# A change to a kernel

A Trainium2 kernel in raw Bass. Each change is traced through the code before it is run; then its result is given, and at the end why.

## The inputs

From the reference program:

~~~python
D_MODEL = 1024
BATCH = 1
SEQ = 512
DEPTH = 2
CHUNK = 64
Q_BLOCK = 128
CONV_K = 4
EPS = 1e-6
GLA_HEADS = 4
GLA_DK = 64
GLA_DV = 128
GLA_QK = GLA_HEADS * GLA_DK
GLA_WIDTH = GLA_HEADS * GLA_DV
GLA_GATE_RANK = 16
GLA_GATE_TEMP = 16.0
DIFF_HEADS = 4
DIFF_DH = 64
DIFF_DV = 2 * DIFF_DH
DIFF_QK = DIFF_HEADS * 2 * DIFF_DH
DIFF_WIDTH = DIFF_HEADS * DIFF_DV
MIX_WIDTH = GLA_WIDTH + DIFF_WIDTH
GLA_CONV_WIDTH = 2 * GLA_QK + GLA_WIDTH
SPLIT_SIZES = (GLA_QK, GLA_QK, GLA_WIDTH, GLA_GATE_RANK, GLA_WIDTH,
               DIFF_QK, DIFF_QK, DIFF_WIDTH, DIFF_WIDTH)
IN_WIDTH = 2 * GLA_QK + 2 * GLA_WIDTH + GLA_GATE_RANK + 2 * DIFF_QK + 2 * DIFF_WIDTH
DEPTH_2 = 1
CHUNK_2 = 128
A_WIDTH = D_MODEL
A_HEADS = 8
A_HEAD_DIM = A_WIDTH // A_HEADS
B_WIDTH = D_MODEL
B_GROUPS = 16
B_GROUP_DIM = B_WIDTH // B_GROUPS
CONV_WIDTH = 3
D_FF = ((8 * D_MODEL // 3 + 127) // 128) * 128
N_IN = 2 * A_WIDTH + 3 * B_WIDTH + 2 * D_MODEL
_drawn_inputs = setup_inputs
def setup_inputs(seed=0):
    out = dict(first_inputs(seed))
    for name, value in second_inputs(seed + 1).items():
        if name != "x":
            out[name + "_2"] = value
    return out
def setup_inputs(seed=0):
    import zlib
    import numpy as np
    out = dict(_drawn_inputs(seed))
    spreads = {}
    factors = {'norm_g': 7.128,
     'w_gk': 3.165,
     'b_gk': 8.0,
     'gla_norm_g': 8.0,
     'qn_g': 8.0,
     'kn_g': 8.0,
     'lam_q1': 5.909,
     'lam_k1': 4.574,
     'lam_q2': 4.798,
     'lam_k2': 6.183,
     'diff_norm_g': 8.0,
     'sgu_norm_2': 200.0,
     'sgu_b_2': 200.0,
     'ffn2_norm_2': 83.912,
     'ffn1_norm_2': 8.0,
     'ffn1_w_in_2': 2.867,
     'ffn1_w_out_2': 2.875,
     'mix_norm_2': 5.925}
    for name, (base, spread) in spreads.items():
        noise = np.random.default_rng([zlib.crc32(name.encode()), seed]).standard_normal(out[name].shape)
        drawn = base * np.exp(spread * noise) if base else spread * noise
        out[name] = __import__('jax').numpy.asarray(drawn.astype(out[name].dtype))
    for name, factor in factors.items():
        out[name] = (out[name] * factor).astype(out[name].dtype)
    return out
~~~

## The kernel

This version passes the check below. Parts that the changes do not touch are left out, as marked.

~~~python
import math
from contextlib import ExitStack
import numpy as np
import concourse.bass as bass
import concourse.mybir as mybir
F32 = mybir.dt.float32
F32R = mybir.dt.float32r
ALU = mybir.AluOpType
ACT = mybir.ActivationFunctionType
AX_X = mybir.AxisListType.X
P = 128
D = 1024
S = 512
KT = D // P
TB = S // P
EPS = 1e-6
LAYERS = 2
CHUNK = 64
NCH = S // CHUNK
HEADS = 4
DK = 64
RANK = 16
CONV_K = 4
GLA_QK = 256
WIDTH = 512
D_FF = 2816
FT = D_FF // P
FH = FT // 2
CW = 16 * P
FW = FH * P
NEG = -1.0e30
L_CONV, L_Q, L_K, L_V, L_Z, L_OUT = 4, 2, 2, 2, 4, 4
L_UNITS = L_Q + L_K + L_V + L_CONV + L_Z + L_OUT
# ... lines 34 to 43 left out
STEPS = HEADS * TB
# ... lines 45 to 53 left out
def layer_order():
# ... lines 55 to 57 left out
    after = {}
    def put(n, *stage):
        after.setdefault(n, []).append(stage)
# ... lines 61 to 73 left out
    for tb in range(TB):
        put(21 + tb, "turn_v", tb)
    put(25, "k_sums", 1)
    for tb in range(TB):
        put(25 + 2 * tb, "outer", tb)
    put(26, "k_norm")
    for tb in range(TB):
        put(27 + 2 * tb, "read_out", tb)
        put(28 + 2 * tb, "gla_ss", tb)
    put(29, "q_squares", (0, 1))
    put(32, "q_squares", (2, 3))
# ... lines 85 to 88 left out
    put(34, "turn_keys", (2, 3))
    put(34, "q_norm")
# ... lines 91 to 109 stand in the diff
        put(55, "gated_z", 1, tb)
    order = []
    for n, part in enumerate(parts):
# ... lines 113 to 116 left out
                if piece % KT == KT - 1:
                    order.append(("ada_rows", piece // KT))
# ... lines 119 to 131 stand in the diff
def lam_init(l):
    return 0.8 - 0.6 * math.exp(-0.3 * l)
def build(nc, ins, out):
    ctx = ExitStack()
    with ctx:
        def sem(name):
            return ctx.enter_context(nc.semaphore(name))
# ... lines 139 to 146 left out
        def sb(name, shape, dt=F32):
            n = (4 * int(np.prod(shape[1:])) + 31) // 32 * 32
            t = at(name, shape, dt, cursor[0])
            cursor[0] += n
            return t
        ps = ctx.enter_context(nc.psum_tensor("ps", [P, 8, 512], F32))
# ... lines 153 to 162 left out
        sq = sb("sq", [P, 2, S])
        tmp = sb("tmp", [P, 2, S])
# ... lines 165 to 182 left out
        o_g = sb("o_g", [P, LAYERS, 2])
        o_rows = sb("o_rows", [2 * LAYERS, P])
        c_wide = sb("c_wide", [P, KT, 32])
        wgk = sb("wgk", [2 * RANK + 1, LAYERS, GLA_QK])
        glr = sb("glr", [2 * RANK + 1, S])
        wr_raw = sb("wr_raw", [P, LAYERS, KT, RANK])
        cursor[0] = (cursor[0] + ALIGN - 1) // ALIGN * ALIGN
        x = sb("x", [P, KT, S])
# ... lines 191 to 199 stand in the diff
            t = at(name, shape, dt, cursor[0])
            cursor[0] += n
# ... lines 202 to 206 left out
        conv = place("conv", [P, KT, S])
# ... lines 208 to 210 left out
        k_tok = place("k_tok", [P, TB, WIDTH])
# ... lines 212 to 219 left out
        zg = place("zg", [P, TB, 2 * WIDTH])
# ... lines 221 to 223 left out
        k_sq = place("k_sq", [P, TB, 256])
# ... lines 225 to 228 left out
        ss_k = place("ss_k", [P, TB, 8])
        r_qk = place("r_qk", [P, 2, TB, 8])
        nrq = place("nrq", [P, TB, 8])
        smax = place("smax", [P, 2, 2])
        nbias = place("nbias", [P, 2, 2])
# ... lines 234 to 277 left out
        raw_landed = [sem(f"raw_landed{u}") for u in range(2)]
        w_high = sem("w_high")
        w_ready = sem("w_ready")
        half_split = sem("half_split")
# ... lines 282 to 287 stand in the diff
        rank_in = sem("rank_in")
# ... lines 289 to 333 left out
        q_sq = sem("q_sq")
# ... lines 335 to 347 left out
        bias_ready = sem("bias_ready")
# ... lines 349 to 353 left out
        o_copied = sem("o_copied")
# ... lines 355 to 370 left out
        o_normed = sem("o_normed")
# ... lines 372 to 402 left out
        for name, count in (("norm0", 8), ("norm1", 8), ("norm2", 8), ("ffn1", FT), ("norm3", 8), ("norm3b", 8),
                            ("sgb", 2 * 8), ("merge", 8), ("norm4", 8), ("ffn2", FT)):
# ... lines 405 to 410 left out
        segments += [(ins["ffn1_in_stream"], FT, CW), (ins["ffn1_out_stream"], 2 * KT, FW),
                     (ins["mixer_stream"], M_UNITS, CW),
                     (ins["ffn2_in_stream"], FT, CW), (ins["ffn2_out_stream"], 2 * KT, FW)]
        CHUNKS = sum(count for _, count, _ in segments)
        small = [
            (gains, ins["gains"]),
            (conv_w, ins["conv_w"]), (conv2_w, ins["conv2_w"]), (sgu_g, ins["sgu_g"]), (qk_g, ins["qk_g"]),
        ]
        N_SMALL = 16 * (len(small) + 4 + LAYERS)
        @block.sync
# ... lines 421 to 434 stand in the diff
                    sp.wait_ge(w_ready, i * 2 + (chunk + u - 1))
                    sp.dma_start(raw[u][:, 0:size], dram[i * 2 + u]).then_inc(raw_landed[u], 16)
            chunk = 2
            for n, (dram, count, size) in enumerate(segments):
                if n < LAYERS:
                    runs = ((0 if n else 2, L_CONV), (L_CONV + L_Q, L_CONV + L_Q + L_K), (L_CONV, L_CONV + L_Q),
                            (L_CONV + L_Q + L_K, L_UNITS))
                else:
                    runs = ((0, count),)
# ... lines 444 to 447 left out
            sp.wait_ge(y_ready, KT)
            sp.dma_start(out[:, :, 0:HALF], y[:, :, 0:HALF]).then_inc(y_out, 16)
            for n, ks in enumerate((slice(0, Y_POOL[0]), slice(*Y_POOL), slice(Y_POOL[1], KT))):
                if n == 1:
                    sp.wait_ge(y_pool, Y_POOL[1] - Y_POOL[0])
                else:
                    sp.wait_ge(y_ready, KT + 1 + n // 2)
                sp.dma_start(out[:, ks, HALF:S], y[:, ks, HALF:S]).then_inc(y_out, 16)
            sp.wait_ge(y_out, 16 * 4)
        @block.gpsimd
        def _(pool):
# ... lines 459 to 464 left out
            nc.gpsimd.affine_select(out=ident[:], in_=ident[:], compare_op=ALU.not_equal, fill=1.0, base=0,
# ... lines 466 to 474 stand in the diff
                    cols = slice(half * size // 2, (half + 1) * size // 2)
# ... lines 476 to 490 stand in the diff
                nc.gpsimd.tensor_tensor(y[:, k, HALF:S], y[:, k, HALF:S], r_bc[:, HALF:S], ALU.mult
# ... lines 492 to 494 left out
        def _(act):
            def mod_loads():
                act.dma_start(b_ada[:], ins["b_ada"]).then_inc(mod_in, 16)
                act.dma_start(norm_g[:], ins["norm_g"]).then_inc(mod_in, 16)
                act.dma_start(wr_raw[:], ins["w_lr"]).then_inc(rank_in, 16)
            def small_loads(n):
                if n == 0:
                    for dst, src in small:
                        act.dma_start(dst[:], src).then_inc(small_in, 16)
                    return
                act.dma_start(lam_in[:], ins["lam"].to_broadcast([P, LAYERS * 4 * DK])
                              .rearrange("p (l a d) -> p l a d", l=LAYERS, a=4)).then_inc(small_in, 16)
                act.dma_start(o_rows[:], ins["o_g"].rearrange("o (r d) -> (o r) d", r=2 * LAYERS)
                              ).then_inc(small_in, 16)
                for half in range(2):
                    act.dma_start(wgk[half * RANK:(half + 1) * RANK], ins["w_gk"]).then_inc(small_in, 16)
                for l in range(LAYERS):
                    act.dma_start(wgk[2 * RANK:2 * RANK + 1, l], ins["b_gk"][l:l + 1]).then_inc(small_in, 16)
            chain = [0]
            def link(ins_):
                chain[0] += 1
                ins_.then_inc(act_step, 1)
                act.wait_ge(act_step, chain[0])
            def take_high(chunk, i=0):
                if isinstance(i, int) and chunk >= CHUNKS:
# ... lines 520 to 526 stand in the diff
            nc.scalar.activation(c_wide[:, :, 0], c_col[:], ACT.Silu).then_inc(c_ready, 1)
            def late_load(n):
# ... lines 529 to 533 left out
                for la, c0, c1 in LATE_SETS[n // KT]:
# ... lines 535 to 551 left out
            def seam_high(chunk, half):
                u, cols = chunk % 2, slice(half * CW // 2, (half + 1) * CW // 2)
                act.wait_ge(raw_landed[u], 16 * (chunk // 2) + 16)
                nc.scalar.activation(wh[u][:, cols], raw[u][:, cols], ACT.Copy).then_inc(seam_half, 1)
            def output_squares(n, unit, chunk, count, gain=None):
                def both(m):
# ... lines 558 to 573 left out
            def norm(n, splits=True):
# ... lines 575 to 597 left out
                if splits:
                    for k in range(KT):
# ... lines 600 to 605 left out
                        nc.scalar.activation(tmp[:, k % 2], *shifted, **scale_of).then_inc(seam_tmp, 1)
            def high(name, k, dst):
                at_ = SPLIT0[name] + k
                act.wait_ge(tmp_ready, at_ + 1)
                nc.scalar.activation(dst, tmp[:, k % 2], ACT.Copy).then_inc(high_ready, 1)
# ... lines 611 to 613 left out
            take_high(0)
            for l in range(LAYERS):
                unit0 = UNIT0[f"layer{l}"]
                norm(l)
                def empty(stage, j, t):
                    unit = unit0 + PART0[stage] + j
# ... lines 620 to 626 stand in the diff
                    if stage == "conv":
                        dst = u_in[:, 2 * j + t, CONV_K - 1:]
# ... lines 629 to 639 stand in the diff
                    nc.scalar.activation(mix_h[g][:, :, tb * P:tb * P + P],
                                         ps[:, mix_bank(j)].rearrange("p (h c) -> p h c", h=4),
                                         ACT.Copy, scale=o_g[:, l, g:g + 1]).then_inc(mix_high, 1)
                def exps(s):
                    qb, h, n = step(s)
                    b = 2 + 2 * (s % 2)
                    if s >= 2:
                        act.wait_ge(attn_turned, l * STEPS + s - 1)
                    act.wait_ge(bias_ready, l * STEPS + s + 1)
# ... lines 649 to 653 left out
                def copy_turned(s):
                    n = step(s)[2]
                    act.wait_ge(attn_turned, l * STEPS + s + 1)
                    if s >= 2:
                        act.wait_ge(pv_done, l * STEPS + s - 1)
                    nc.scalar.activation(attn_t[:, s % 2, 0:n], ps[:, 6, 0:n], ACT.Copy
                                         ).then_inc(at_copied, 1)
                def copy_o(s):
                    qb, h, _ = step(s)
                    act.wait_ge(pv_done, l * STEPS + s + 1)
                    nc.scalar.activation(o_diff[:, qb, h * P:h * P + P], ps[:, 7, 0:P],
# ... lines 665 to 672 stand in the diff
                    elif stage == "lam":
                        if l == 0:
# ... lines 675 to 679 left out
                    elif stage == "gate_rows":
                        if l:
                            act.wait_ge(gate_rows, 1)
                            nc.scalar.activation(sumsq[:, 0:256], ps[:, 4, 0:256], ACT.Copy).then_inc(gate_copied, 1)
# ... lines 684 to 708 left out
                    elif stage == "turn_v":
                        tb = at_[0]
                        act.wait_ge(gv_turned, l * TB + tb + 1)
                        nc.scalar.activation(gv[:, tb], ps[:, 4 + tb % 2], ACT.Copy).then_inc(gv_ready, 1)
                    elif stage == "read_out":
                        tb = at_[0]
                        act.wait_ge(gla_o, l * TB + tb + 1)
                        nc.scalar.activation(o_gla[:, tb].rearrange("p (a b c) -> p a b c", a=2, b=2),
                                             ps[:, 6:8, 0:256].rearrange("p b (a c) -> p a b c", a=2),
                                             ACT.Copy).then_inc(gla_copied, 1)
                    elif stage == "k_norm":
# ... lines 720 to 725 stand in the diff
                    elif stage == "q_norm":
                        act.wait_ge(q_ss, l + 1)
                        nc.scalar.activation(r_qk[:, 1].rearrange("p b (h m) -> p b h m", m=2),
                                             ps[:, 4].rearrange("p (b h r) -> p b h r", b=TB, h=HEADS)[:, :, :, 0:2],
                                             ACT.Sqrt, bias=eps[:, 0:1], scale=1.0 / DK).then_inc(q_root, 1)
# ... lines 731 to 733 left out
                    elif stage == "turn_keys":
                        for h in at_[0]:
                            act.wait_ge(k_turned, l * HEADS + h + 1)
                            nc.scalar.activation(kf[:, h], ps[:, 2 + h % 2], ACT.Copy).then_inc(kf_ready, 1)
# ... lines 738 to 741 left out
                    elif stage == "attn":
# ... lines 743 to 747 left out
                        if s < STEPS:
                            exps(s)
                    elif stage == "mix":
                        mix_highs(at_[0])
                    elif stage == "z_act":
                        if at_[0] == 0:
                            for j in range(2):
                                act.wait_ge(banks_free[j], emptied(unit0 + PART0["z"] + j, 1))
# ... lines 756 to 762 stand in the diff
                        act.wait_ge(o_var, 2 * l + 2)
                        nc.scalar.activation(sd_o[:, 1], ss_o[:, 1], ACT.Sqrt, bias=eps[:, 0:1],
# ... lines 765 to 772 left out
                out_unit = unit0 + L_UNITS - L_OUT
                output_squares(l + 1, out_unit, out_unit, L_OUT, gains[:, 0] if l == LAYERS - 1 else None)
            def ffn(name, n, late, next_gain=None):
# ... lines 776 to 780 left out
                split = SPLIT0[name]
# ... lines 782 to 901 left out
        def _(pe):
# ... lines 903 to 909 left out
            def half_ready(i, chunk, u, half):
                pe.wait_ge(w_ready if half else half_split, i * 2 + (chunk + u + 1))
            def chunk_ready(i, chunk, u):
                for half in range(2):
                    half_ready(i, chunk, u, half)
# ... lines 915 to 925 left out
            def token_block(u, tb, bank):
                cols = slice(tb * P, tb * P + P)
                dst = ps[:, bank + tb // 2, (tb % 2) * 256:(tb % 2) * 256 + 256]
                for k in range(KT):
                    w = slice(k * 256, k * 256 + 256)
                    nc.tensor.matmul(dst, xh[:, k, cols], wh[u][:, w], start=(k == 0), stop=False)
                    nc.tensor.matmul(dst, xl[:, k, cols], wh[u][:, w], start=False, stop=False)
                    last = nc.tensor.matmul(dst, xh[:, k, cols], wl[u][:, w], start=False,
                                            stop=(k == KT - 1))
                return last
# ... lines 936 to 1076 left out
            for l in range(LAYERS):
                unit0 = UNIT0[f"layer{l}"]
# ... lines 1079 to 1110 left out
                def part(stage, j, p):
                    unit = unit0 + PART0[stage] + j
                    u, t, half = unit % 2, p // 2, p % 2
                    if (stage, j) == ("conv", 0):
# ... lines 1115 to 1135 stand in the diff
                    pe.wait_ge(o_normed, l * 8 + j + 1)
                    for h in range(HEADS):
                        last = nc.tensor.transpose(ps[:, mix_bank(j), h * P:h * P + P],
                                                   o[g][:, tb, h * P:h * P + P], ident[:])
                    last.then_inc(o_turned, 1)
                def first_out(u, t, ks):
                    for k in ks:
                        cols = slice((t * KT + k) * P, (t * KT + k + 1) * P)
                        g, h = k // HEADS, k % HEADS
                        last = products(ps[:, 2 * u + t], (wh[u][:, cols], wl[u][:, cols]),
                                        (mix_h[g][:, h], mix_l[g][:, h]), k == 0, k == KT - 1)
                    if ks[-1] == KT - 1:
                        last.then_inc(tile_done, 1)
# ... lines 1149 to 1153 left out
                def score(s):
                    qb, h, n = step(s)
                    queries, lows = slice(qb * P, qb * P + P), k_low[:, 0:qb + 1, h * P:h * P + P]
                    for i, qx in enumerate((q_high, q_low, q_high)):
                        for m in range(2):
                            rows = slice(64 * m, 64 * m + 64)
                            dst = ps[:, 2 + 2 * (s % 2) + m, 0:n]
# ... lines 1161 to 1167 left out
                def turn(s):
                    qb = step(s)[0]
                    pe.wait_ge(attn_ready, l * STEPS + s + 1)
                    if s:
                        pe.wait_ge(at_copied, l * STEPS + s)
                    for kb in range(qb + 1):
# ... lines 1174 to 1176 left out
                def pv(s):
                    qb, h, _ = step(s)
# ... lines 1179 to 1186 stand in the diff
                                                v[:, kb, h * P:h * P + P], start=(kb == 0), stop=(kb == qb))
                    last.then_inc(pv_done, 1)
                def outer(tb):
                    if tb:
                        pe.wait_ge(state_ready, l * NCH + 2 * tb)
                    for p in range(2):
                        for half in range(2):
                            rows = slice(64 * half, 64 * half + 64)
# ... lines 1195 to 1214 left out
                for stage, *at_ in ORDER:
# ... lines 1216 to 1268 left out
                    elif stage == "turn_k":
                        pe.wait_ge(conv_act, l * KT + 4)
                        pe.wait_ge(decay_exp, 2 * l + 2)
                        for tb in range(TB):
                            for p in range(2):
                                c0 = (tb % 2) * 256 + p * P
# ... lines 1275 to 1318 left out
                    elif stage == "attn":
                        s = at_[0]
                        if s == 0:
                            pe.wait_ge(k_low_ready, (l + 1) * HEADS)
# ... lines 1323 to 1329 left out
                        if s < STEPS:
                            score(s)
                    elif stage == "mix":
                        turn_output(at_[0])
# ... lines 1334 to 1356 stand in the diff
                        out_unit_of(i, u)
            def ffn(name, n, late):
                unit, chunk = UNIT0[name], CHUNK0[name]
                if late:
                    first_feature_unit(unit, chunk, (xh, xl), SPLIT0[f"norm{n}"], n)
# ... lines 1362 to 1371 left out
                def output_tile(i, m, low0=None):
                    claim(i, unit, m)
                    for half in range(2):
                        pe.wait_ge(half_split, i * 4 + (chunk + 2 * m + half + 1))
                        pe.wait_ge(w_ready, i * 4 + (chunk + 2 * m + half + 1))
                        for kk in range(FH):
# ... lines 1378 to 1380 left out
                            cols = slice(kk * P, kk * P + P)
# ... lines 1382 to 1398 left out
                for c in range(2):
                    toks = slice(c * HALF, c * HALF + HALF)
                    for half in range(2):
                        for kk in range(FH):
# ... lines 1403 to 1406 left out
                            k, cols = half * FH + kk, slice(kk * P, kk * P + P)
# ... lines 1408 to 1462 left out
        def _(dve):
            chain = [0]
            def link(ins_):
                chain[0] = chain[0] + 1
                ins_.then_inc(dve_step, 1)
                dve.wait_ge(dve_step, chain[0])
# ... lines 1469 to 1606 left out
            for b in range(2):
                ks = range(4 * b, 4 * b + 4)
# ... lines 1609 to 1611 left out
                both = mod[:, 0, 0:16].rearrange("p (a k) -> p a k", a=2)[:, :, 4 * b:4 * b + 4]
# ... lines 1613 to 1632 left out
            for l in range(LAYERS):
                unit0 = UNIT0[f"layer{l}"]
# ... lines 1635 to 1639 left out
                def copied(stage, j, t=1):
                    unit = unit0 + PART0[stage] + j
                    dve.wait_ge(banks_free[unit % 2], emptied(unit, t))
                def head_sums(g, tb):
                    o_sq = conv[:, 2 + tb % 2]
                    link(nc.vector.tensor_tensor(o_sq, o[g][:, tb], o[g][:, tb], ALU.mult))
                    link(nc.vector.tensor_reduce(ss_o[:, g, tb],
                                                 o_sq.rearrange("p (h d) -> p h d", d=P), AX_X, ALU.add))
                def gated_r(g, tb):
                    heads = o[g][:, tb].rearrange("p (h d) -> p h d", d=P)
                    link(nc.vector.tensor_tensor(heads, heads,
# ... lines 1651 to 1668 stand in the diff
                    link(nc.vector.reciprocal(rz[:, s % TB], zs[:, s % 2]))
                    link(nc.vector.tensor_scalar(share[:, s % 2], rz[:, s % TB, 1:2], zs[:, s % 2, 0:1],
                                                 neglam[:, l:l + 1], ALU.mult, ALU.mult))
                    nc.vector.scalar_tensor_tensor(out=prob[:, s % 2, 0:n], in0=ps[:, 3 + 2 * (s % 2), 0:n],
                                                   scalar=share[:, s % 2], in1=prob[:, s % 2, 0:n],
                                                   op0=ALU.mult, op1=ALU.add).then_inc(attn_ready, 1)
                def mix_lows(j):
# ... lines 1676 to 1678 left out
                    nc.vector.scalar_tensor_tensor(out=mix_l[g][:, :, tb * P:tb * P + P],
                                                   in0=ps[:, mix_bank(j)].rearrange("p (h c) -> p h c", h=4),
                                                   scalar=o_g[:, l, g:g + 1], in1=hi.bitcast(F32),
                                                   op0=ALU.mult, op1=ALU.subtract).then_inc(mix_low, 1)
                for stage, *at_ in ORDER:
# ... lines 1684 to 1717 left out
                    elif stage == "conv":
# ... lines 1719 to 1722 left out
                        for j in range(1, CONV_K):
                            ins_ = nc.vector.scalar_tensor_tensor(
# ... lines 1725 to 1741 left out
                    elif stage == "outer":
                        for c in (2 * at_[0], 2 * at_[0] + 1):
# ... lines 1744 to 1746 left out
                            for p in range(2):
                                if c == 0:
                                    ins_ = nc.vector.tensor_copy(states[:, 0, p], ps[:, 4, p * 256:p * 256 + 256])
                                else:
                                    ins_ = nc.vector.scalar_tensor_tensor(
                                        out=states[:, c, p], in0=states[:, c - 1, p], scalar=aend[:, p, c:c + 1],
                                        in1=ps[:, 4 + c % 2, p * 256:p * 256 + 256], op0=ALU.mult, op1=ALU.add)
                                if p == 0:
                                    link(ins_)
                            ins_.then_inc(state_ready, 1)
                    elif stage == "gla_ss":
                        dve.wait_ge(gla_copied, l * TB + at_[0] + 1)
# ... lines 1759 to 1769 stand in the diff
                            nc.vector.tensor_tensor(k_low[:, :, h * P:h * P + P],
                                                    ps[:, 2 + h % 2].rearrange("p (b c) -> p b c", b=TB),
                                                    kf[:, h].bitcast(F32).rearrange("p (b c) -> p b c", b=TB),
                                                    ALU.subtract).then_inc(k_low_ready, 1)
                    elif stage == "q_halves":
                        for j in range(2):
                            dve.wait_ge(q_high_ready, 2 * l + j + 1)
                            heads = slice(2 * j, 2 * j + 2)
                            nc.vector.scalar_tensor_tensor(out=q_low[:, heads], in0=q[:, heads], scalar=qkg[:, l:l + 1],
                                                           in1=q_high[:, heads].bitcast(F32), op0=ALU.mult,
                                                           op1=ALU.subtract).then_inc(q_low_ready, 1)
# ... lines 1781 to 1790 stand in the diff
                        dve.wait_ge(k_root, l + 1)
                        link(nc.vector.reciprocal(r_qk[:, 0], r_qk[:, 0]))
                        keys = k_tok[:].rearrange("p b (g d) -> p (b g) d", d=DK)
                        rk = r_qk[:, 0].rearrange("p b g -> p (b g)").unsqueeze(2)
                        nc.vector.tensor_tensor(keys, keys, rk.to_broadcast([P, TB * 8, DK]), ALU.mult
# ... lines 1796 to 1802 left out
                    elif stage == "attn":
                        s = at_[0]
                        if 1 <= s <= STEPS:
                            combine(s - 1)
                        if s < STEPS:
# ... lines 1808 to 1816 stand in the diff
                        if g == 1 and tb == 0:
# ... lines 1818 to 1822 left out
                    elif stage == "mix":
# ... lines 1824 to 1831 left out
            def ffn(name, n, gain, late=False, next_gain=None):
# ... lines 1833 to 1837 left out
                unit, split = UNIT0[name], SPLIT0[name]
# ... lines 1839 to 1959 left out
    both = np.stack([_tiles(a).reshape(P, KT, n, P), _tiles(b).reshape(P, KT, n, P)])
# ... lines 1961 to 1998 left out
    at, cols = 0, {}
    for name, n in (("gq", 256), ("gk", 256), ("gv", 512), ("lr", RANK), ("gz", 512), ("dq", 512),
                    ("dk", 512), ("dv", 512), ("dz", 512)):
        cols[name] = slice(at, at + n)
# ... lines 2003 to 2014 left out
    gates, projections = _feature_chunks(g_a, g_b), _feature_chunks(w_proj_a_2[0], w_proj_b_2[0])
# ... lines 2016 to 2020 left out
    ins = {name: nc.dram_tensor(name, a.shape, F32, kind="ExternalInput").ap() for name, a in arrays.items()}
# ... lines 2022 to 2025 left out
~~~

## The check

Each version is built for the chip and then run in the instruction-level simulator with its race detector on. The run must end, and the outputs must be finite and agree with the reference within bounds. A version can fail by a data race, a semaphore race, a deadlock, NaN or inf, wrong values, a read of memory that it has not written, or a refusal by the build. The simulator fills memory that was never written with NaN and refuses most reads of bytes that still belong to an earlier tile.

## Change 1, to the kernel above

~~~diff
--- before.py
+++ after.py
@@ -91,19 +91,19 @@
     for s in range(STEPS + 3):
         put(35 + s, "attn", s)
         if s >= 6 and s % 4 == 2 and s < STEPS:
-            put(36 + s, "diff_ss", 3 - (s - 6) // 4)
+            put(36 + s, "diff_ss", (s - 6) // 4)
     for tb in range(TB):
         put(36 + tb, "gated_r", 0, tb)
     put(51, "z_act", 0)
     put(52, "z_act", 1)
     for tb in range(TB):
         put(52, "gated_z", 0, tb)
-    put(53, "diff_ss", 0)
+    put(53, "diff_ss", TB - 1)
     put(53, "mix", 0)
     put(53, "mix", 1)
     put(53, "diff_root")
-    put(54, "mix", 2)
-    put(54, "mix", 3)
+    put(53, "mix", 2)
+    put(53, "mix", 3)
     for tb in range(TB):
         put(55, "gated_r", 1, tb)
     for tb in range(TB):
@@ -119,13 +119,19 @@
         order += [("ada_turn", half) for half in range(2) if n == (17, 30)[half]]
         order += after.get(n, [])
     return order
+PAIR0, PAIRS, TURNED_PAIRS = L_CONV, 6, (0, 2)
+QUERY_BLOCKS = (0, 3, 2, 1)
+PASS_STEPS = (((0, (0, 1, 2, 3)),), ((1, (0, 1)), (0, (4, 5))), ((1, (2, 3)), (0, (6, 7))), ((1, (4, 5, 6, 7)),))
+LAST_STEPS = (((0, (0, 1, 4, 5)),), ((1, (0, 1)), (0, (2, 3))), ((1, (4, 5)), (0, (6, 7))), ((1, (2, 3, 6, 7)),))
+OUT_QUARTERS = (0, 2, 1, 3)
+QW = CW // 4
 ORDER = layer_order()
 PART0 = {"conv": 0, "k": L_CONV, "q": L_CONV + L_K, "v": L_CONV + L_K + L_Q,
          "z": L_CONV + L_Q + L_K + L_V}
 def emptied(unit, t):
     return 2 * (unit // 2) + 3 + t
 def step(s):
-    qb, h = TB - 1 - s // HEADS, s % HEADS
+    qb, h = QUERY_BLOCKS[s // HEADS], s % HEADS
     return qb, h, P * (qb + 1)
 def mix_bank(j):
     return 2 + j if j < TB else j
@@ -191,9 +197,10 @@
         at_xh = cursor[0]
         xh = sb("xh", [P, KT, S], F32R)
         xl = sb("xl", [P, KT, S], F32R)
-        raw = [sb(f"raw{u}", [P, CW]) for u in range(2)]
-        wh = [sb(f"wh{u}", [P, CW], F32R) for u in range(2)]
-        wl = [sb(f"wl{u}", [P, CW], F32R) for u in range(2)]
+        raw_both = sb("raw_both", [P, 2, CW])
+        wh_both = sb("wh_both", [P, 2, CW], F32R)
+        wl_both = sb("wl_both", [P, 2, CW], F32R)
+        raw, wh, wl = ([both[:, u] for u in range(2)] for both in (raw_both, wh_both, wl_both))
         arena = cursor[0]
         def place(name, shape, dt=F32):
             n = (4 * int(np.prod(shape[1:])) + 31) // 32 * 32
@@ -282,6 +289,10 @@
         half_used = sem("half_used")
         seam_half = sem("seam_half")
         seam_tmp = sem("seam_tmp")
+        quarter_high = [sem(f"quarter_high{u}") for u in range(2)]
+        quarter_low = sem("quarter_low")
+        quarter_used = sem("quarter_used")
+        diff_gated = sem("diff_gated")
         tile_done = sem("tile_done")
         banks_free = [sem(f"banks_free{u}") for u in range(2)]
         small_in = sem("small_in")
@@ -421,14 +432,14 @@
         def _(sp):
             sp.dma_start(c_col[:], ins["c_col"]).then_inc(c_in, 16)
             sp.dma_start(x[:], ins["x_t"]).then_inc(x_in, 16)
-            sp.dma_start(raw[0][:], ins["layer0_stream"][0]).then_inc(raw_landed[0], 16)
+            sp.dma_start(raw[0], ins["layer0_stream"][0]).then_inc(raw_landed[0], 16)
             for b in range(2):
                 for j in range(TB):
                     for a in range(2):
                         sp.dma_start(ada_w[b][:, 2 * j:2 * j + 2, a],
                                      ins["w_ada"][0, 2 * j:2 * j + 2, :, a * D + b * S:a * D + b * S + S]
                                      .rearrange("k p c -> p k c")).then_inc(ada_landed[b * TB + j], 16)
-            sp.dma_start(raw[1][:], ins["layer0_stream"][1]).then_inc(raw_landed[1], 16)
+            sp.dma_start(raw[1], ins["layer0_stream"][1]).then_inc(raw_landed[1], 16)
             def load_pair(dram, size, i, chunk):
                 for u in range(2):
                     sp.wait_ge(half_split, i * 2 + (chunk + u - 1))
@@ -466,9 +477,9 @@
                                     pattern=[[-1, P]], channel_multiplier=1).then_inc(pool_step, 1)
             nc.gpsimd.affine_select(out=later[:], in_=later[:], compare_op=ALU.is_gt, fill=0.0, base=0,
                                     pattern=[[-1, P]], channel_multiplier=1).then_inc(pool_step, 1)
-            def split(size, i, chunk, u, halves=False):
+            def split(size, i, chunk, plain, u, halves=False):
                 if not halves:
-                    pool.wait_ge(w_high, i * 2 + (chunk + u + 1))
+                    pool.wait_ge(w_high, i * 2 + (plain + u + 1))
                 for half in range(2):
                     if halves:
                         pool.wait_ge(seam_half, 2 * (chunk > 1) + half + 1)
@@ -476,15 +487,39 @@
                     last = nc.gpsimd.tensor_tensor(wl[u][:, cols], raw[u][:, cols], wh[u][:, cols].bitcast(F32),
                                                    ALU.subtract)
                     last.then_inc(half_split if half == 0 else w_ready, 1)
-            chunk = 0
+            def split_pair(n, separate):
+                outputs = n % PAIRS == PAIRS - 1
+                for n_ in range(4):
+                    f = OUT_QUARTERS[n_] if outputs else n_
+                    cols = slice(f * QW, f * QW + QW)
+                    if outputs and n_ == 1:
+                        pool.wait_ge(diff_gated, n // PAIRS + 1)
+                    pool.wait_ge(quarter_high[0], 4 * n + n_ + 1)
+                    if separate:
+                        pool.wait_ge(quarter_high[1], 4 * (n // PAIRS * len(TURNED_PAIRS)
+                                                           + TURNED_PAIRS.index(n % PAIRS)) + n_ + 1)
+                    last = nc.gpsimd.tensor_tensor(wl_both[:, :, cols], raw_both[:, :, cols],
+                                                   wh_both[:, :, cols].bitcast(F32), ALU.subtract)
+                    if f % 2 == 0:
+                        last.then_inc(quarter_low, 1)
+                    else:
+                        last.then_inc(half_split if f == 1 else w_ready, 2)
+            chunk = plain = 0
             for n, (_, count, size) in enumerate(segments):
-                if n < LAYERS:
-                    for u in range(2):
-                        split(size, 0, chunk - n, u, halves=(u == 1))
-                with pool.Fori(1 if n < LAYERS else 0, count // 2) as i:
-                    for u in range(2):
-                        split(size, i, chunk - min(n + 1, LAYERS), u)
-                chunk += count
+                runs = ((0, PAIR0), (PAIR0 + 2 * PAIRS, L_UNITS)) if n < LAYERS else ((0, count),)
+                for c0, c1 in runs:
+                    if n < LAYERS and c0:
+                        for pair in range(PAIRS):
+                            split_pair(n * PAIRS + pair, pair in TURNED_PAIRS)
+                    seam = n < LAYERS and c0 == 0
+                    if seam:
+                        for u in range(2):
+                            split(size, 0, chunk, plain, u, halves=(u == 1))
+                        plain -= 1
+                    with pool.Fori(1 if seam else 0, (c1 - c0) // 2) as i:
+                        for u in range(2):
+                            split(size, i, chunk, plain, u)
+                    plain += c1 - c0
             pool.wait_ge(end_gain, KT - 1)
             pool.wait_ge(end_r, 1)
             for k in range(*Y_POOL):
@@ -520,7 +555,7 @@
                     return
                 u = chunk % 2
                 act.wait_ge(raw_landed[u], i * 16 + (16 * (chunk // 2) + 16))
-                nc.scalar.activation(wh[u][:], raw[u][:], ACT.Copy).then_inc(w_high, 1)
+                nc.scalar.activation(wh[u], raw[u], ACT.Copy).then_inc(w_high, 1)
             act.wait_ge(c_in, 16)
             nc.scalar.activation(c_act[:], c_col[:], ACT.Silu).then_inc(c_ready, 1)
             act.wait_ge(pool_step, 5)
@@ -620,7 +655,7 @@
                     u = unit % 2
                     act.wait_ge(tile_done, 2 * unit + t + 1)
                     last = (stage, j) == ("z", L_Z - 1)
-                    if t and not last:
+                    if t and stage == "conv" and j < 2:
                         take_high(unit + 2)
                     bank = ps[:, t]
                     func = ACT.Silu if last else ACT.Copy
@@ -629,11 +664,27 @@
                     elif stage == "q":
                         dst = q[:, 2 * j + t]
                     else:
-                        dst = {"k": k_tok, "v": v, "z": zg}[stage][:, 2 * t:2 * t + 2, 256 * j:256 * j + 256]
-                        bank = bank.rearrange("p (b c) -> p b c", b=2)
+                        tb, c0 = 2 * (j % 2) + t, j // 2 * WIDTH
+                        dst = {"k": k_tok, "v": v, "z": zg}[stage][:, tb, c0:c0 + WIDTH]
+                    if t == 0 and stage in ("conv", "q") and unit >= unit0 + 2:
+                        half_high(unit + 2, t)
                     nc.scalar.activation(dst, bank, func).then_inc(banks_free[u], 1)
-                    if t and last:
-                        take_high(unit + 2)
+                    if t == 1 and stage in ("conv", "q") and unit >= unit0 + 2:
+                        half_high(unit + 2, t)
+                def half_high(chunk, half):
+                    u = chunk % 2
+                    cols = slice(2 * half * QW, 2 * half * QW + 2 * QW)
+                    act.wait_ge(raw_landed[u], 16 * (chunk // 2) + 16)
+                    nc.scalar.activation(wh[u][:, cols], raw[u][:, cols], ACT.Copy).then_inc(quarter_high[u], 2)
+                def next_quarter(unit, n_, f):
+                    if n_ < 2:
+                        used = (unit - unit0 - PAIR0) // 2
+                        act.wait_ge(quarter_used, 2 * (4 * l + (0, None, 1, 2, 3)[used]) + n_ + 1)
+                    cols = slice(f * QW, f * QW + QW)
+                    for u in range(2):
+                        act.wait_ge(raw_landed[u], 16 * ((unit + 1) // 2) + 16)
+                    nc.scalar.activation(wh_both[:, :, cols], raw_both[:, :, cols], ACT.Copy
+                                         ).then_inc(quarter_high[0], 1)
                 def mix_highs(j):
                     g, tb = j // TB, j % TB
                     act.wait_ge(o_turned, l * 8 + j + 1)
@@ -665,8 +716,17 @@
                                          ACT.Copy, scale=rz[:, s % TB, 0:1]).then_inc(o_copied, 1)
                 for stage, *at_ in ORDER:
                     if stage == "part":
-                        if at_[2] % 2:
-                            empty(at_[0], at_[1], at_[2] // 2)
+                        kind, j, p = at_
+                        if kind in ("conv", "q"):
+                            if p % 2:
+                                empty(kind, j, p // 2)
+                            continue
+                        if p >= 2:
+                            empty(kind, j, p - 2)
+                        if j % 2:
+                            for n_ in ((), (0,), (1,), (2, 3))[p]:
+                                next_quarter(unit0 + PART0[kind] + j, n_,
+                                             OUT_QUARTERS[n_] if (kind, j) == ("z", L_Z - 1) else n_)
                     elif stage == "lr":
                         act.wait_ge(glr_done, l + 1)
                         nc.scalar.activation(glr[0:2 * RANK], ps[0:2 * RANK, 4], ACT.Copy).then_inc(glr_copied, 1)
@@ -720,6 +780,11 @@
                         act.wait_ge(k_var, l + 1)
                         nc.scalar.activation(r_qk[:, 0], ss_k[:], ACT.Sqrt, bias=eps[:, 0:1], scale=1.0 / DK
                                              ).then_inc(k_root, 1)
+                    elif stage == "q_squares":
+                        for h in at_[0]:
+                            unit = unit0 + PART0["q"] + h // 2
+                            act.wait_ge(banks_free[unit % 2], emptied(unit, h % 2))
+                            nc.scalar.activation((sq, tmp)[h // 2][:, h % 2], q[:, h], ACT.Square).then_inc(q_sq, 1)
                     elif stage == "q_sums":
                         act.wait_ge(q_rows, l + 1)
                         nc.scalar.activation(sumsq[:], ps[:, 5], ACT.Copy).then_inc(q_copied, 1)
@@ -756,7 +821,7 @@
                             gates = zg[:, :, 0:WIDTH]
                         else:
                             act.wait_ge(banks_free[0], emptied(unit0 + PART0["z"] + 2, 1))
-                            gates = zg[:, :, WIDTH:WIDTH + 256]
+                            gates = zg[:, 0:2, WIDTH:2 * WIDTH]
                         nc.scalar.activation(gates, gates, ACT.Silu).then_inc(z_act, 1)
                     elif stage == "diff_root":
                         nc.scalar.activation(spare[:, 0:1], eps[:, 0:1], ACT.Sqrt)
@@ -1115,21 +1180,44 @@
                         if p == 0 and l:
                             first_feature_unit(unit0, unit0, (xh, xl), SPLIT0[f"norm{l}"])
                         return
-                    if half == 0:
-                        pe.wait_ge(banks_free[(unit - 1) % 2], emptied(unit - 1, t))
                     if stage in ("conv", "q"):
+                        if half == 0:
+                            pe.wait_ge(banks_free[(unit - 1) % 2], emptied(unit - 1, t))
                         if half == 0:
                             half_ready(0, unit, 0, t)
                         for k in range(half * KT // 2, (half + 1) * KT // 2):
                             cols = slice((t * KT + k) * P, (t * KT + k + 1) * P)
                             last = products(ps[:, t], (wh[u][:, cols], wl[u][:, cols]),
                                             (xh[:, k], xl[:, k]), k == 0, k == KT - 1)
+                        if half:
+                            last.then_inc(tile_done, 1)
+                        return
+                    for b, ks in (LAST_STEPS if (stage, j) == ("z", L_Z - 1) else PASS_STEPS)[p]:
+                        if ks[0] == 0:
+                            pe.wait_ge(banks_free[(unit - 1) % 2], emptied(unit - 1, b))
+                        if u == 0 and b == 0:
+                            for f in range(ks[0] // 2, ks[-1] // 2 + 1):
+                                pair_ready(unit, f)
+                        last = token_steps(2 * u + b, b, ks)
+                        if ks[-1] == KT - 1:
+                            last.then_inc(tile_done, 1)
+                        elif u and b == 1:
+                            last.then_inc(quarter_used, 1)
+                def pair_ready(chunk, f):
+                    n = l * PAIRS + (chunk - unit0 - PAIR0) // 2
+                    if f % 2 == 0:
+                        pe.wait_ge(quarter_low, 2 * n + f // 2 + 1)
                     else:
-                        if p == 0:
-                            chunk_ready(0, unit, 0)
-                        last = token_block(u, p, 0)
-                    if half:
-                        last.then_inc(tile_done, 1)
+                        pe.wait_ge(half_split if f == 1 else w_ready, chunk + 2)
+                def token_steps(tb, bank, ks):
+                    cols = slice(tb * P, tb * P + P)
+                    dst = ps[:, bank].rearrange("p (a c) -> p a c", a=2)
+                    for k in ks:
+                        w = slice(k * 256, k * 256 + 256)
+                        nc.tensor.matmul(dst, xh[:, k, cols], wh_both[:, :, w], start=(k == 0), stop=False)
+                        nc.tensor.matmul(dst, xl[:, k, cols], wh_both[:, :, w], start=False, stop=False)
+                        last = nc.tensor.matmul(dst, xh[:, k, cols], wl_both[:, :, w], start=False, stop=(k == KT - 1))
+                    return last
                 out_unit = unit0 + L_UNITS - L_OUT
                 def turn_output(j):
                     g, tb = j // TB, j % TB
@@ -1179,8 +1267,8 @@
                     pe.wait_ge(at_copied, l * STEPS + s + 1)
                     if s:
                         pe.wait_ge(o_copied, l * STEPS + s)
-                    if s in (0, 2):
-                        u = s // 2
+                    if s in (0, HEADS):
+                        u = s // HEADS
                         pe.wait_ge(banks_free[u], emptied(unit0 + PART0["v"] + u, 1))
                     for kb in range(qb + 1):
                         last = nc.tensor.matmul(ps[:, 7, 0:P], attn_t[:, s % 2, kb * P:kb * P + P],
@@ -1334,23 +1422,22 @@
                 pe.wait_ge(mix_low, l * 8 + TB)
                 gla = range(HEADS)
                 pe.wait_ge(banks_free[1], emptied(out_unit - 1, 0))
-                half_ready(0, out_unit, 0, 0)
+                pair_ready(out_unit, 0)
                 first_out(0, 0, gla)
+                first_out(1, 0, gla)
+                turn_output(4)
+                turn_output(5)
                 for u in range(2):
                     claim(0, out_unit, u)
-                half_ready(0, out_unit, 0, 1)
+                pair_ready(out_unit, 2)
                 first_out(0, 1, gla)
-                turn_output(4)
-                turn_output(5)
-                half_ready(0, out_unit, 1, 0)
-                first_out(1, 0, gla)
                 turn_output(6)
                 turn_output(7)
-                half_ready(0, out_unit, 1, 1)
                 first_out(1, 1, gla)
                 pe.wait_ge(mix_low, (l + 1) * 8)
                 for u in range(2):
                     for t in range(2):
+                        pair_ready(out_unit, 1 + 2 * t)
                         first_out(u, t, range(HEADS, KT))
                 with pe.Fori(1, L_OUT // 2) as i:
                     for u in range(2):
@@ -1651,18 +1738,25 @@
                                                  r_o[:, g, tb].unsqueeze(2).to_broadcast([P, HEADS, P]), ALU.mult))
                 def gated_z(g, tb):
                     dve.wait_ge(z_act, 2 * l + g + 1)
-                    if g:
-                        copied("z", L_Z - 1, tb // 2)
+                    if g and tb >= 2:
+                        copied("z", L_Z - 1, tb % 2)
                     nc.vector.tensor_tensor(o[g][:, tb], zg[:, tb, g * WIDTH:(g + 1) * WIDTH], o[g][:, tb], ALU.mult
                                             ).then_inc(o_normed, 1)
+                    if g == 1 and tb == TB - 2:
+                        dve.wait_ge(o_normed, l * 8 + TB + tb + 1)
+                        dve.sem_inc(diff_gated, 1)
                 def biases(s):
                     qb, h, n = step(s)
                     b = 2 + 2 * (s % 2)
                     dve.wait_ge(scores, 2 * (l * STEPS + s) + 2)
                     link(nc.vector.memset(ps[0:64, b:b + 2, n - 64:n], NEG))
                     link(nc.vector.tensor_reduce(smax[:, s % 2], ps[:, b:b + 2, 0:n], AX_X, ALU.max))
-                    nc.vector.tensor_tensor(nbias[:, s % 2], smax[:, s % 2], nrq[:, qb, 2 * h:2 * h + 2], ALU.mult
-                                            ).then_inc(bias_ready, 1)
+                    for m in range(2):
+                        ins_ = nc.vector.tensor_scalar(nbias[:, s % 2, m:m + 1], smax[:, s % 2, m:m + 1],
+                                                       nrq[:, qb, 2 * h + m:2 * h + m + 1], None, ALU.mult)
+                        if m == 0:
+                            link(ins_)
+                    ins_.then_inc(bias_ready, 1)
                 def combine(s):
                     n = step(s)[2]
                     dve.wait_ge(exp_done, 2 * (l * STEPS + s) + 2)
@@ -1759,11 +1853,6 @@
                         head_sums(0, at_[0])
                         if at_[0] == TB - 1:
                             dve.sem_inc(o_var, 1)
-                    elif stage == "q_squares":
-                        for h in at_[0]:
-                            copied("q", h // 2, h % 2)
-                            nc.vector.tensor_tensor((sq, tmp)[h // 2][:, h % 2], q[:, h], q[:, h], ALU.mult
-                                                    ).then_inc(q_sq, 1)
                     elif stage == "turn_keys":
                         for h in at_[0]:
                             dve.wait_ge(kf_ready, l * HEADS + h + 1)
@@ -1781,10 +1870,11 @@
                     elif stage == "k_sums":
                         j = at_[0]
                         copied("k", j)
-                        keys = k_tok[:, :, 256 * j:256 * j + 256]
-                        link(nc.vector.tensor_tensor(k_sq[:], keys, keys, ALU.mult))
-                        link(nc.vector.tensor_reduce(ss_k[:, :, 4 * j:4 * j + 4],
-                                                     k_sq[:].rearrange("p b (g d) -> p b g d", d=DK), AX_X, ALU.add))
+                        keys = k_tok[:, 2 * j:2 * j + 2]
+                        squares_ = k_sq[:].rearrange("p (b a) c -> p b (a c)", b=2)
+                        link(nc.vector.tensor_tensor(squares_, keys, keys, ALU.mult))
+                        link(nc.vector.tensor_reduce(ss_k[:, 2 * j:2 * j + 2],
+                                                     squares_.rearrange("p b (g d) -> p b g d", d=DK), AX_X, ALU.add))
                         if j:
                             dve.sem_inc(k_var, 1)
                     elif stage == "k_norm":
@@ -1808,9 +1898,9 @@
                             biases(s)
                     elif stage == "diff_ss":
                         qb = at_[0]
-                        dve.wait_ge(o_copied, l * STEPS + HEADS * (TB - qb))
-                        head_sums(1, qb)
-                        if qb == 0:
+                        dve.wait_ge(o_copied, l * STEPS + HEADS * (qb + 1))
+                        head_sums(1, QUERY_BLOCKS[qb])
+                        if qb == TB - 1:
                             dve.sem_inc(o_var, 1)
                     elif stage == "gated_r":
                         g, tb = at_
~~~

### Trace

1. Hunks in order.
 - layer_order: "diff_ss" indices now count up, and "mix" 2 and 3 move to position 53.
 - New constants. `step` takes `QUERY_BLOCKS` (0, 3, 2, 1).
 - raw, wh and wl become views of `raw_both`, `wh_both`, `wl_both`.
 - New semaphores: quarter_high[2], quarter_low, quarter_used, diff_gated.
 - sp: `raw[0]` in place of `raw[0][:]`.
 - pool: `split` gains `plain`; `split_pair` is new; the segment loop is rewritten.
 - act: `empty`, `half_high`, `next_quarter`, "part", "q_squares" and the z_act slice.
 - pe: `part`, `pair_ready`, `token_steps`, the pv waits and the output order.
 - dve: gated_z, biases, k_sums, diff_ss; q_squares removed.

2. Query order. s=0..3 give qb=0, n=128; s=4..7 give qb=3, n=512. pv at s=0 reads v block 0 and waits for v unit 0 with t=1. s=HEADS waits for v unit 1 before reading blocks 0..3. The new drain stores `tb = 2*(j%2)+t`, so unit 0 holds blocks 0 and 1. Covered by `if s in (0, HEADS)`.

3. diff_ss. s=6, 10, 14 give indices 0, 1, 2 at positions 42, 46, 50, and index 3 comes at 53. `o_copied >= l*16 + 4*(qb+1)` matches the block's last head, and `head_sums(1, QUERY_BLOCKS[qb])` names the matching tokens. Each index occurs once.

4. Layout of pairs. Chunks 4,5 are k, 6,7 q, 8,9 v, 10-13 z and 14,15 the first outputs: six pairs from PAIR0=4. half_high fires from conv units 2,3 (chunks 4,5, pair 0) and q units 6,7 (chunks 8,9, pair 2), matching TURNED_PAIRS. next_quarter fires from units 5, 9, 11, 13, serving pairs 1, 3, 4, 5. quarter_high[0] gains 2+2 or 1×4 per pair, so 4n+4 holds either way. quarter_high[1] gains 4 per turned pair, as its wait expects.

5. Could next_quarter overwrite wh that PE still reads? quarter_used rises twice in each u=1 token unit, at p=1 and p=2. Unit 5 maps to 0, and its n_=0 waits for 1, after bank 1 took k 0,1; bank 0 took them at p=0. n_=1 waits for 2, after k 2,3 on bank 1. n_=2,3 follow `empty(kind, j, 1)`, hence tile_done. In the last unit f=2 (k 4,5) waits for the p=2 step `(1, (4, 5))`. Closed by `quarter_used, 2 * (4 * l + ...) + n_ + 1`.

6. half_high: unit 2, t=0 writes columns 0:1024 of wh[0] after tile_done 5, exactly the columns that product finished with. No overlap there.

7. token_steps: the moving operand [128, 2, 256] gives N=512 into one 2 KiB bank, fp32. Start at k=0 and stop at k=7 are kept per bank. The interleaved groups use different banks, so neither clears the other's bits; the Trainium skill's PSUM page puts the clear at one bank by the quadrants written.

8. Could the diff_gated wait deadlock? Pool holds f=2 of the output pair until gated_z(1, 2) has completed. That needs zg from unit 13 (tile_done and ACT's drain) and o_var, not f=2. PE reaches `pair_ready(out_unit, 2)` only after first_out on f=0 and turn_output(4), (5). No cycle shows in the printed lines.

9. gated_z(1, tb): blocks 0,1 come from z unit 2 through z_act on `zg[:, 0:2, ...]`; blocks 2,3 are drained with Silu by unit 13, and `copied("z", L_Z - 1, tb % 2)` covers t=0 and 1. biases: nbias columns 0 and 1 take one per-partition scalar each; the first is linked before the incrementing one.

10. k_sums: k unit j now fills blocks 2j and 2j+1 over all 512 columns. Squares need 2×512 elements per partition, and k_sq has 4×256. Equal sizes.

11. Pool's w_high count in layer 0. u=0 waits for 1; u=1 uses seam_half. Then plain=-1, and i=1 gives 2 and 3 for chunks 2 and 3. plain becomes 3; chunks 16 and 17 wait for 4 and 5. plain becomes 5; layer 1's first chunk waits for 6. ACT issues take_high for chunks 0, 2, 3, 16, 17 and then 18, so the sixth is chunk 18. These numbers hold.

12. Does `chunk` still advance in the pool loop? The old body ended with `chunk += count`, and passed `chunk - n`, which is 18-1=17 for n=1. The new body sets `chunk = plain = 0` and its only update is `plain += c1 - c0` (plus `plain -= 1`). The hunk is contiguous, so nothing hides between its lines. Every split call therefore receives chunk=0.

13. Where is it used? `pool.wait_ge(seam_half, 2 * (chunk > 1) + half + 1)`. Layer 0: 1 and 2, right, served by the two halves of chunk 1. Layer 1 needs 3 and 4 for chunk 19; with chunk=0 it waits for 1 and 2 again, both met since layer 0. No raw_landed wait stands in Pool's split, so this semaphore was its only ordering.

14. Consequence. After chunk 18's split (w_high 6), Pool runs the two subtracts of chunk 19 at once. They read raw[1], which sp fills by DMA under raw_landed[1], and wh[1], which ACT's seam_high writes; they write wl[1], which held chunk 17, used by PE in the last output unit. Nothing remains to order Pool after that DMA or that ACT write. half_split and w_ready also rise early, so PE may take stale weights.

15. Could take_high(18) come after seam_high(19) on ACT and so cover it? The lines that place those calls are left out. In layer 0 `take_high(0)` precedes norm(0). In layer 1 raw[0]/wh[0] become free before raw[1]/wh[1], so chunk 18 is naturally the earlier one. No printed line gives the reverse order.

16. Weighing: drains, pairs, quarter counts and query order all close. The stale `chunk` is met at the start of layer 1: Pool touches raw[1], wh[1] and wl[1] unordered with the DMA, ACT and PE. Stale values would follow, but the race detector should report the accesses first. The forecast is a data race.

Verdict before the run: it fails with a data race (chance of passing: 6 in 100).

### Result

The version failed with a data race.

~~~text
RaceCondition: Single-core race (core 0)
READ(raw_both_87) without proper synchronization with prior op WRITE(raw_both_87) that updates raw_landed1 to 160, but this READ only waited on raw_landed1 >= 144. The prior op is SDMA packets on HWDGE queue of SP (qSPDynamicHW) engines 0,1,2,3,4,5,6,7,8,9,10,11,12,13,14,15 (#37 on engine 0).
Prior Instruction I-277 :  SP DMACopy out=[dt.float32@raw_both_87_set+2048:[[4096, 128], [1, 2048]], R64[SP_bcreg0_lo:SP_bcreg0_hi]] in=[dt.float32@layer1_stream_set:R[SP_tmp_275][[2048, 128], [1, 2048]], R64[SP_bcreg0_lo:SP_bcreg0_hi]] queue=qSPDynamicHW mode=Copy oob_is_err=True cce_op=AluOpType.bypass single_packet=False ant_dge_precooked=True  update:S[raw_landed1]+=16
Current Instruction I-599 :  PL TensorTensor wait:S[seam_half]>=1 out=[dt.float32r@wl_both_89_set+2048:[[4096, 128], [1, 1024]]] in=[dt.float32@raw_both_87_set+2048:[[4096, 128], [1, 1024]], dt.float32@wh_both_88_set+2048:[[4096, 128], [1, 1024]]] op=AluOpType.subtract  update:S[half_split]++1
~~~

## Trying a fix

Steps 12 to 14 found it: I-599 is Pool's first subtract of chunk 19, waiting on `seam_half` 1 instead of 3. The missing `raw_landed1` count 160 is 16*(19//2)+16; 144 belongs to chunk 17. The repair restores the lost `chunk += count` once per segment.

~~~diff
--- before.py
+++ after.py
@@ -521,4 +521,5 @@
                             split(size, i, chunk, plain, u)
                     plain += c1 - c0
+                chunk += count
             pool.wait_ge(end_gain, KT - 1)
             pool.wait_ge(end_r, 1)
~~~

With `chunk` at 18 when n is 1, the seam waits become 3 and 4, which ACT's `seam_high` supplies after the DMA reaches 160. `chunk` serves nothing else in `split`, so the `w_high` counts stay 6 for chunk 18 and 7, 8 for chunks 20, 21. Layer 1's pair counts and the map in `next_quarter` also close. The remaining risk is a fault after the layer seam, or wrong values, that the race hid; no printed line shows one. Chance of passing: 82 in 100.

The patched version passed the check.

The pass confirms that the seam needed its advancing `chunk`, and that no second fault shows in the simulator; the patched version was not run on a chip. The patch cures the fault: Pool waits for layer 1's own `seam_high` writes, which follow their `raw_landed` waits. It adds no other wait and gives up no part of the change. No printed line shows another place to mend.

## Why change 1 failed

The rule that decides is in the code and on the Trainium skill's DMA page: only a DMA's full completion count means that its data has landed. Pool's seam `split` has no `raw_landed` wait, so `seam_half` has to carry that order. Before the change `chunk += count` and `chunk - n`, 17 for layer 1, made the thresholds 3 and 4. A chip could be harmed too: Pool could subtract stale raw and `wh` data and release wrong weights (not run).

The trace in hindsight. The forecast was right, and for the real cause. Steps 12 and 13 decided it: no line advances `chunk`, so "it waits for 1 and 2 again". Recounted: `plain` runs 0, -1, 3, 5, and the quarter counts, pairs and `quarter_used` values agree. Of step 14's conflicts, the DMA's on `raw[1]` is the reported one; those with ACT's `wh[1]` and with PE over `wl[1]` are likely and not named. Step 11's sequence of `take_high` calls and step 15's order rest partly on left-out lines. The message settles step 15: nothing covered the read. The pass of the patched version supports the closes in steps 2 to 11 in the simulator.

To carry over. When a rewritten loop splits one counter into two, check every remaining use of the old name: a counter that is no longer advanced can turn a later pass's semaphore threshold into one already met by the first pass.
